# Start-up reordering, half-major layout of the residual stream, and a reworked RMS scaling in the feed-forward blocks

A Trainium2 kernel in Tile, reviewed for correctness before it was run.

## The reference

~~~python
import jax, jax.numpy as jnp
from jax import lax
import numpy as np
D_MODEL = 1024
BATCH = 1
SEQ = 512
DEPTH = 2
D_FF = 2816
LRU_WIDTH = 1024
LRU_HEADS = 4
LRU_HEAD_DIM = LRU_WIDTH // LRU_HEADS
LRU_CONV = 4
LRU_PAD = (2, 1)
LRU_C = 8.0
SC_WIDTH = 512
SC_CONV = 3
SC_PAD = (1, 1)
SGU_WIDTH = 512
SGU_HEADS = 4
SGU_HEAD_DIM = SGU_WIDTH // SGU_HEADS
CHUNK = 128
N_BRANCH = 3
EPS = 1e-6
_PART = (LRU_WIDTH, LRU_WIDTH, SC_WIDTH, SC_WIDTH, SC_WIDTH,
         SGU_WIDTH, SGU_WIDTH, N_BRANCH * D_MODEL)
D_IN = sum(_PART)
SPLIT_POINTS = tuple(int(p) for p in np.cumsum(_PART)[:-1])
kernel_name = "hybrid_rglru_shortconv_sgu_encoder"
def rmsnorm(x, g):
    xf = x.astype(jnp.float32)
    y = xf * lax.rsqrt(jnp.mean(xf * xf, axis=-1, keepdims=True) + EPS)
    return y.astype(x.dtype) * g
def layernorm(x, g, b):
    xf = x.astype(jnp.float32)
    mu = jnp.mean(xf, axis=-1, keepdims=True)
    var = jnp.mean(jnp.square(xf - mu), axis=-1, keepdims=True)
    return ((xf - mu) * lax.rsqrt(var + EPS)).astype(x.dtype) * g + b
def swiglu(h, w_gate, w_up, w_down):
    return (jax.nn.silu(h @ w_gate) * (h @ w_up)) @ w_down
def depthwise_conv(x, w, pad):
    c = x.shape[-1]
    return lax.conv_general_dilated(
        x, w[:, None, :], window_strides=(1,), padding=[pad],
        dimension_numbers=("NWC", "WIO", "NWC"), feature_group_count=c)
def _lin_combine(left, right):
    a_l, b_l = left
    a_r, b_r = right
    return a_l * a_r, a_r * b_l + b_r
def rg_lru(x, w_a, b_a, w_x, b_x, lam, reverse):
    bsz, s, wdt = x.shape
    xh = x.reshape(bsz, s, LRU_HEADS, LRU_HEAD_DIM)
    r = jax.nn.sigmoid(jnp.einsum("bshd,hde->bshe", xh, w_a).reshape(bsz, s, wdt) + b_a)
    i = jax.nn.sigmoid(jnp.einsum("bshd,hde->bshe", xh, w_x).reshape(bsz, s, wdt) + b_x)
    log_a = (-LRU_C * jax.nn.softplus(-lam.astype(jnp.float32))) * r.astype(jnp.float32)
    a = jnp.exp(log_a)
    u = (i * x).astype(jnp.float32) * jnp.sqrt(-jnp.expm1(2.0 * log_a))
    _, h = lax.associative_scan(_lin_combine, (a, u), reverse=reverse, axis=1)
    return h.astype(x.dtype)
def spatial_gating(u, v, ln_g, ln_b, w_s, b_s):
    u = jax.nn.gelu(u)
    v = layernorm(jax.nn.gelu(v), ln_g, ln_b)
    bsz, s, _ = v.shape
    vc = v.reshape(bsz, s // CHUNK, CHUNK, SGU_HEADS, SGU_HEAD_DIM)
    mixed = jnp.einsum("gpq,bnqgc->bnpgc", w_s, vc) + b_s.T[:, :, None]
    return u * mixed.reshape(bsz, s, SGU_WIDTH)
def mixer_block(h, w_in, lru_conv_w, lru_conv_b, lru_wa, lru_ba, lru_wx, lru_bx,
                lru_lambda, lru_w_out, sc_conv_w, sc_w_out, sgu_ln_g, sgu_ln_b,
                sgu_w_s, sgu_b, sgu_w_out, w_o):
    z = h @ w_in
    lru_gate, lru_x, sc_b, sc_c, sc_x, sgu_u, sgu_v, merge = jnp.split(z, SPLIT_POINTS, axis=-1)
    xc = depthwise_conv(lru_x, lru_conv_w, LRU_PAD) + lru_conv_b
    h_fwd = rg_lru(xc, lru_wa[0], lru_ba[0], lru_wx[0], lru_bx[0], lru_lambda[0], reverse=False)
    h_bwd = rg_lru(xc, lru_wa[1], lru_ba[1], lru_wx[1], lru_bx[1], lru_lambda[1], reverse=True)
    y_a = ((h_fwd + h_bwd) * jax.nn.gelu(lru_gate)) @ lru_w_out
    y_b = (sc_b * depthwise_conv(sc_c * sc_x, sc_conv_w, SC_PAD)) @ sc_w_out
    y_c = spatial_gating(sgu_u, sgu_v, sgu_ln_g, sgu_ln_b, sgu_w_s, sgu_b) @ sgu_w_out
    g = jax.nn.sigmoid(merge).reshape(*merge.shape[:-1], N_BRANCH, D_MODEL)
    m = g[..., 0, :] * y_a + g[..., 1, :] * y_b + g[..., 2, :] * y_c
    return m @ w_o
def setup_inputs(seed: int = 0) -> dict:
    key = jax.random.key(seed)
    ks = iter(jax.random.split(key, 32))
    L, D, F = DEPTH, D_MODEL, D_FF
    def w(shape, fan_in):
        return jax.random.normal(next(ks), shape, jnp.float32) * (fan_in ** -0.5)
    def gain(shape):
        return 1.0 + 0.02 * jax.random.normal(next(ks), shape, jnp.float32)
    def bias(shape):
        return 0.02 * jax.random.normal(next(ks), shape, jnp.float32)
    a0 = jax.random.uniform(next(ks), (L, 2, LRU_WIDTH), jnp.float32, 0.9, 0.999)
    s0 = a0 ** (1.0 / LRU_C)
    lru_lambda = jnp.log(s0) - jnp.log1p(-s0)
    return {
        "x": jax.random.normal(next(ks), (BATCH, SEQ, D), jnp.float32),
        "ffn1_pre_g": gain((L, D)),
        "ffn1_w_gate": w((L, D, F), D),
        "ffn1_w_up": w((L, D, F), D),
        "ffn1_w_down": w((L, F, D), F),
        "ffn1_post_g": gain((L, D)),
        "mix_pre_g": gain((L, D)),
        "w_in": w((L, D, D_IN), D),
        "lru_conv_w": w((L, LRU_CONV, LRU_WIDTH), LRU_CONV),
        "lru_conv_b": bias((L, LRU_WIDTH)),
        "lru_wa": w((L, 2, LRU_HEADS, LRU_HEAD_DIM, LRU_HEAD_DIM), LRU_HEAD_DIM),
        "lru_ba": bias((L, 2, LRU_WIDTH)),
        "lru_wx": w((L, 2, LRU_HEADS, LRU_HEAD_DIM, LRU_HEAD_DIM), LRU_HEAD_DIM),
        "lru_bx": bias((L, 2, LRU_WIDTH)),
        "lru_lambda": lru_lambda,
        "lru_w_out": w((L, LRU_WIDTH, D), LRU_WIDTH),
        "sc_conv_w": w((L, SC_CONV, SC_WIDTH), SC_CONV),
        "sc_w_out": w((L, SC_WIDTH, D), SC_WIDTH),
        "sgu_ln_g": gain((L, SGU_WIDTH)),
        "sgu_ln_b": bias((L, SGU_WIDTH)),
        "sgu_w_s": w((L, SGU_HEADS, CHUNK, CHUNK), CHUNK),
        "sgu_b": bias((L, SGU_HEADS, CHUNK)),
        "sgu_w_out": w((L, SGU_WIDTH, D), SGU_WIDTH),
        "w_o": w((L, D, D), D),
        "mix_post_g": gain((L, D)),
        "ffn2_pre_g": gain((L, D)),
        "ffn2_w_gate": w((L, D, F), D),
        "ffn2_w_up": w((L, D, F), D),
        "ffn2_w_down": w((L, F, D), F),
        "ffn2_post_g": gain((L, D)),
    }
def reference(x, ffn1_pre_g, ffn1_w_gate, ffn1_w_up, ffn1_w_down, ffn1_post_g,
              mix_pre_g, w_in, lru_conv_w, lru_conv_b, lru_wa, lru_ba, lru_wx, lru_bx,
              lru_lambda, lru_w_out, sc_conv_w, sc_w_out, sgu_ln_g, sgu_ln_b,
              sgu_w_s, sgu_b, sgu_w_out, w_o, mix_post_g,
              ffn2_pre_g, ffn2_w_gate, ffn2_w_up, ffn2_w_down, ffn2_post_g):
    for l in range(DEPTH):
        f1 = swiglu(rmsnorm(x, ffn1_pre_g[l]), ffn1_w_gate[l], ffn1_w_up[l], ffn1_w_down[l])
        x = x + 0.5 * rmsnorm(f1, ffn1_post_g[l])
        mx = mixer_block(rmsnorm(x, mix_pre_g[l]), w_in[l], lru_conv_w[l], lru_conv_b[l],
                         lru_wa[l], lru_ba[l], lru_wx[l], lru_bx[l], lru_lambda[l],
                         lru_w_out[l], sc_conv_w[l], sc_w_out[l], sgu_ln_g[l], sgu_ln_b[l],
                         sgu_w_s[l], sgu_b[l], sgu_w_out[l], w_o[l])
        x = x + rmsnorm(mx, mix_post_g[l])
        f2 = swiglu(rmsnorm(x, ffn2_pre_g[l]), ffn2_w_gate[l], ffn2_w_up[l], ffn2_w_down[l])
        x = x + 0.5 * rmsnorm(f2, ffn2_post_g[l])
    return x
_first_inputs = setup_inputs
def setup_inputs(seed=0):
    import zlib
    import numpy as np
    out = dict(_first_inputs(seed))
    spreads = {}
    factors = {'ffn1_post_g': 2.987,
     'lru_ba': 64.0,
     'lru_bx': 57.195,
     'sgu_ln_g': 18.926,
     'sgu_ln_b': 17.671,
     'sgu_b': 17.719,
     'ffn2_pre_g': 3.929,
     'ffn2_post_g': 5.98,
     'mix_post_g': 3.2}
    for name, (base, spread) in spreads.items():
        noise = np.random.default_rng([zlib.crc32(name.encode()), seed]).standard_normal(out[name].shape)
        drawn = base * np.exp(spread * noise) if base else spread * noise
        out[name] = __import__('jax').numpy.asarray(drawn.astype(out[name].dtype))
    for name, factor in factors.items():
        out[name] = (out[name] * factor).astype(out[name].dtype)
    return out
_narrow_inputs = setup_inputs
def setup_inputs(seed=0):
    out = dict(_narrow_inputs(seed))
    wider = {'lru_conv_b': 4.11, 'lru_wa': 3.13, 'lru_ba': 3.51, 'lru_lambda': 3.05, 'ffn2_post_g': 3.3}
    for name, times in wider.items():
        mean = out[name].mean()
        out[name] = (mean + times * (out[name] - mean)).astype(out[name].dtype)
    return out
_drawn_inputs = setup_inputs
def setup_inputs(seed=0):
    import zlib
    import numpy as np
    out = dict(_drawn_inputs(seed))
    spreads = {}
    factors = {}
    for name, (base, spread) in spreads.items():
        noise = np.random.default_rng([zlib.crc32(name.encode()), seed]).standard_normal(out[name].shape)
        drawn = base * np.exp(spread * noise) if base else spread * noise
        out[name] = __import__('jax').numpy.asarray(drawn.astype(out[name].dtype))
    for name, factor in factors.items():
        out[name] = (out[name] * factor).astype(out[name].dtype)
    return out
~~~

## The kernel before

This version passed the check below.

~~~python
from contextlib import ExitStack
import numpy as np
import concourse.bass as bass
import concourse.tile as tile
from concourse import mybir
from concourse._compat import with_exitstack
F32 = mybir.dt.float32
F32R = mybir.dt.float32r
AF = mybir.ActivationFunctionType
ALU = mybir.AluOpType
PSUM = bass.MemoryType.PSUM
L = 2
ROOTS = "natural_log_exp_and_others"
P = 128
S = 512
D = 1024
KD = D // P
FF = 2816
HS = 256
GROUPS = (7, 7, 8)
SKEW = 3
AHEAD = 4
LEAD = 3
EPS = 1e-6
HALVES = (slice(0, HS), slice(HS, S))
FULL = slice(0, S)
O_GATE, O_LX, O_SB, O_SC, O_SX, O_U, O_V, O_M = 0, 1024, 2048, 2560, 3072, 3584, 4096, 4608
C_F1PRE, C_F1POST, C_MPRE, C_MPOST, C_F2PRE, C_F2POST = 0, 8, 16, 24, 32, 40
C_CW, C_CB, C_BA, C_BX, C_LAM, C_SCW = 48, 80, 88, 104, 120, 136
NC = 148
def plan():
    units = []
    for l in range(L):
        for f in (1, 2):
            if f == 2:
                units += [(("in", l, O_LX + 128 * c), 1024) for c in range(8)]
                units += [(("v", l, j), 1024) for j in range(4)]
                for t in range(4):
                    units += [(("in", l, o + 128 * t), 1024) for o in (O_SC, O_SX, O_SB)]
                units += [(("in", l, O_U + 128 * g), 1024) for g in range(4)]
                for i in range(4):
                    units.append((("br", "sc_w_out", l, 2 * i), 1024))
                    units += [(("in", l, O_M + 1024 + 128 * (2 * i + j)), 1024) for j in range(2)]
                for h in range(4):
                    units += [(("rg", l, h, d), 1024) for d in range(2)]
                    units += [(("in", l, O_GATE + 128 * (2 * h + j)), 1024) for j in range(2)]
                    units.append((("br", "sgu_w_out", l, 2 * h), 1024))
                    units += [(("in", l, O_M + 2048 + 128 * (2 * h + j)), 1024) for j in range(2)]
                for d in range(8):
                    units.append((("in", l, O_M + 128 * d), 1024))
                    units.append((("sq", "lru_w_out", l, d), 1024))
                units += [(("sq", "w_o", l, d), 1024) for d in range(8)]
            m0 = 0
            for g in GROUPS:
                for m in range(m0, m0 + g):
                    units += [((w, f, l, m), 1024) for w in ("gate", "up")]
                units += [(("down", f, l, m0, g, d), g * 128) for d in range(8)]
                m0 += g
    return units
def unit_array(key, a):
    kind = key[0]
    if kind == "in":
        _, l, c = key
        w = a["w_in"][l][:, c:c + 128]
    elif kind in ("gate", "up"):
        _, f, l, m = key
        w = a[f"ffn{f}_w_{kind}"][l][:, 128 * m:128 * m + 128]
    elif kind == "sq":
        _, n, l, d = key
        w = a[n][l][:, 128 * d:128 * d + 128]
    elif kind == "down":
        _, f, l, m0, g, d = key
        w = a[f"ffn{f}_w_down"][l][128 * m0:128 * (m0 + g), 128 * d:128 * d + 128]
    elif kind == "v":
        _, l, j = key
        w = a["w_in"][l][256 * j:256 * j + 256, O_V:O_V + 512]
    elif kind == "br":
        _, n, l, d = key
        w = a[n][l][:, 128 * d:128 * d + 256].reshape(4, P, 2, 128)
        return w.transpose(1, 2, 0, 3)
    elif kind == "rg":
        _, l, h, d = key
        w = np.stack([a["lru_wa"][l, d, h], a["lru_wx"][l, d, h]]).reshape(2, 2, P, 256)
        return w.transpose(2, 0, 1, 3)
    return w.reshape(-1, P, w.shape[-1]).transpose(1, 0, 2)
def per_channel(v):
    return v.reshape(-1, P).T
def layouts(a):
    units = plan()
    flat = np.empty(sum(n for _, n in units) * P, np.float32)
    o = 0
    for key, n in units:
        flat[o:o + P * n].reshape(P, n)[:] = unit_array(key, a).reshape(P, n)
        o += P * n
    cst = np.empty((P, L * NC), np.float32)
    for l in range(L):
        parts = [a[n][l] for n in ("ffn1_pre_g", "ffn1_post_g", "mix_pre_g", "mix_post_g", "ffn2_pre_g", "ffn2_post_g")]
        parts += [a["lru_conv_w"][l], a["lru_conv_b"][l], a["lru_ba"][l], a["lru_bx"][l], a["lru_lambda"][l], a["sc_conv_w"][l]]
        cst[:, l * NC:(l + 1) * NC] = np.concatenate([per_channel(v) for v in parts], axis=1)
    rows = np.stack([np.stack([a["sgu_ln_g"][l], a["sgu_ln_b"][l], a["sgu_b"][l].reshape(-1)]) for l in range(L)])
    ws = np.ascontiguousarray(a["sgu_w_s"].transpose(3, 0, 1, 2)).reshape(P, L * 512)
    xt = a["x"][0].T.reshape(KD, P, S).transpose(1, 0, 2)
    return {
        "xt": np.ascontiguousarray(xt), "cst": cst, "rows": rows.reshape(1, -1).copy(), "ws": ws, "wp": flat,
    }
class Weights:
    def __init__(self, nc, wp, raw_p, slot_p, ahead):
        self.nc, self.wp, self.raw_p, self.slot_p = nc, wp, raw_p, slot_p
        self.units = plan()
        self.loaded, self.n, self.used, self.off, self.ahead = 0, 0, 0, 0, ahead
        self.raw = []
        self.ready = {}
    def load(self):
        n = self.units[self.loaded][1]
        raw = self.raw_p.tile([P, 1024], F32, tag="raw", name="raw")[:, :n]
        self.nc.sync.dma_start(out=raw, in_=self.wp[self.off:self.off + P * n].rearrange("(p n) -> p n", p=P))
        self.raw.append(raw)
        self.loaded += 1
        self.off += P * n
    def prep(self):
        if not self.raw:
            self.load()
        raw, n = self.raw.pop(0), self.units[self.n][1]
        w = self.slot_p.tile([P, 2, 1024], F32R, tag="slot", name="w")
        hi, lo = w[:, 0, :n], w[:, 1, :n]
        high = self.nc.scalar.activation(out=hi, in_=raw, func=AF.Copy)
        low = self.nc.vector.tensor_tensor(out=lo, in0=raw, in1=hi.bitcast(F32), op=ALU.subtract)
        self.ready[self.n] = w
        self.n += 1
        return high, low
    def take(self, key):
        assert self.units[self.used][0] == key, (self.units[self.used], key)
        while self.n < len(self.units) and self.n <= self.used + self.ahead:
            self.prep()
        self.used += 1
        return self.ready.pop(self.used - 1)
@with_exitstack
def trunk(ctx: ExitStack, tc: tile.TileContext, xt: bass.AP, cst: bass.AP, rows: bass.AP, ws: bass.AP, wp: bass.AP, out: bass.AP):
    nc = tc.nc
    const = ctx.enter_context(tc.tile_pool(name="const", bufs=1))
    slot_p = ctx.enter_context(tc.tile_pool(name="slots", bufs=21))
    raw_p = ctx.enter_context(tc.tile_pool(name="raws", bufs=3))
    tmp = ctx.enter_context(tc.tile_pool(name="tmp", bufs=12))
    row_p = ctx.enter_context(tc.tile_pool(name="rowp", bufs=1))
    ps_p = ctx.enter_context(tc.tile_pool(name="psp", bufs=7, space=PSUM))
    st_p = ctx.enter_context(tc.tile_pool(name="stp", bufs=1, space=PSUM))
    def t2(name, dt=F32):
        return tmp.tile([P, S], dt, tag="t2", name=name)
    def bank(name="ps"):
        return ps_p.tile([P, S], F32, tag="ps", name=name)
    def pairs(name, n):
        tiles = []
        def at(k, part, ts=FULL):
            while len(tiles) <= k // 2:
                tiles.append(slot_p.tile([P, 2, 2, S], F32R, tag="slot", name=name))
            return tiles[k // 2][:, k % 2, part, ts]
        return at
    wt = Weights(nc, wp, raw_p, slot_p, ahead=AHEAD)
    x = [slot_p.tile([P, 4, S], F32, tag="slot", name="x") for _ in range(2)]
    c = const.tile([P, L * NC], F32, name="c")
    nc.sync.dma_start(out=c, in_=cst)
    for ts in HALVES:
        for k in range(0, KD, 2):
            nc.sync.dma_start(out=x[k // 4][:, k % 4:k % 4 + 2, ts], in_=xt[:, k:k + 2, ts])
            if ts is HALVES[0] and k in (2, 6):
                wt.load()
    nc.scalar.preload_act_table_set(ROOTS)
    ones = const.tile([P, P], F32, name="ones")
    nc.vector.memset(ones, 1.0 / D)
    def col(l, j):
        return c[:, l * NC + j:l * NC + j + 1]
    def after(a, b):
        tc.add_manual_dep(a.ins, b.ins.name, mybir.DependencyInfo(mybir.DependencyClass.NoSync, mybir.DependencyReason.DATA), reason="table set")
    def halved():
        for l in range(L):
            for j in (C_F1POST, C_F2POST):
                v = c[:, l * NC + j:l * NC + j + 8]
                nc.vector.tensor_scalar(out=v, in0=v, scalar1=0.5, scalar2=None, op0=ALU.mult)
    def derived(last):
        n = 16
        lam = const.tile([P, L, n], F32, name="lam")
        for l in range(L):
            v = nc.vector.tensor_copy(out=lam[:, l], in_=c[:, l * NC + C_LAM:l * NC + C_LAM + n])
            after(v, last)
        neg, s, w, w2, q = (const.tile([P, L, n], F32, name=f"d{i}") for i in range(5))
        nc.scalar.activation(out=s, in_=lam, func=AF.Abs)
        nc.scalar.activation(out=s, in_=s, func=AF.Sigmoid, scale=-1.0)
        nc.vector.tensor_scalar(out=neg, in0=lam, scalar1=-1.0, scalar2=0.0, op0=ALU.mult, op1=ALU.max)
        nc.vector.tensor_scalar(out=w, in0=s, scalar1=-1.0, scalar2=2.0, op0=ALU.mult, op1=ALU.add)
        nc.vector.reciprocal(out=w, in_=w)
        nc.vector.tensor_tensor(out=w, in0=w, in1=s, op=ALU.mult)
        nc.vector.tensor_tensor(out=w2, in0=w, in1=w, op=ALU.mult)
        terms = 9
        nc.vector.memset(q, 1.0 / (2 * terms - 1))
        for i in range(terms - 2, -1, -1):
            nc.vector.tensor_tensor(out=q, in0=q, in1=w2, op=ALU.mult)
            nc.vector.tensor_scalar(out=q, in0=q, scalar1=1.0 / (2 * i + 1), scalar2=None, op0=ALU.add)
        nc.vector.tensor_tensor(out=q, in0=q, in1=w, op=ALU.mult)
        nc.vector.scalar_tensor_tensor(out=q, in0=q, scalar=2.0, in1=neg, op0=ALU.mult, op1=ALU.add)
        pos = const.tile([P, L, n], F32, name="cpos")
        ngt = const.tile([P, L, n], F32, name="cneg")
        nc.vector.tensor_scalar(out=pos, in0=q, scalar1=8.0, scalar2=None, op0=ALU.mult)
        nc.vector.tensor_scalar(out=ngt, in0=q, scalar1=-8.0, scalar2=None, op0=ALU.mult)
        return pos, ngt
    later = []
    def mm3(ps, w_hi, w_lo, a_hi, a_lo, first, last):
        nc.tensor.matmul(out=ps, lhsT=w_hi, rhs=a_hi, start=first, stop=False)
        nc.tensor.matmul(out=ps, lhsT=w_hi, rhs=a_lo, start=False, stop=False)
        behind(nc.tensor.matmul(out=ps, lhsT=w_lo, rhs=a_hi, start=False, stop=last))
    def behind(mm):
        for wait in list(later):
            wait[0] -= 1
            if wait[0] <= 0:
                if wait[0] == 0:
                    after(wait[1], mm)
                later.remove(wait)
    def gemm(ps, w, a, n, ts=FULL, base=0, ks=None):
        for k in ks or range(n):
            o = base + 128 * k
            mm3(ps, w[:, 0, o:o + 128], w[:, 1, o:o + 128], a(k, 0, ts), a(k, 1, ts), k == 0, k == n - 1)
    def halfgemm(ps, w, a, n, ts, ks=None):
        for k in ks or range(n):
            o = 128 * k
            nc.tensor.matmul(out=ps.rearrange("p (a t) -> p a t", a=2), lhsT=w[:, 0, o:o + 128], rhs=a(k, slice(0, 2), ts), start=k == 0, stop=False)
            behind(nc.tensor.matmul(out=ps[:, :HS], lhsT=w[:, 1, o:o + 128], rhs=a(k, 0, ts), start=False, stop=k == n - 1))
    def fold(dst, ps):
        nc.scalar.activation(out=dst, in_=ps[:, HS:], func=AF.Copy)
        nc.vector.tensor_tensor(out=dst, in0=dst, in1=ps[:, :HS], op=ALU.add)
    def split(dst, k, src, ts=FULL):
        nc.scalar.activation(out=dst(k, 0, ts), in_=src, func=AF.Copy)
        nc.vector.tensor_tensor(out=dst(k, 1, ts), in0=src, in1=dst(k, 0, ts).bitcast(F32), op=ALU.subtract)
    def roots(anchor):
        load = nc.scalar.preload_act_table_set(ROOTS)
        after(load, anchor)
        return load
    def rstd(acc, r, load, steps):
        ps = st_p.tile([P, S], F32, tag="st", name="st")[:, :HS]
        mm = nc.tensor.matmul(out=ps, lhsT=ones, rhs=acc, start=True, stop=True)
        later.append([steps, mm])
        t = t2("rt")
        r0, sq = t[:, :HS], t[:, HS:]
        ln = nc.scalar.activation(out=r0, in_=ps, func=AF.Ln)
        if load is not None:
            after(ln, load)
        nc.scalar.activation(out=r0, in_=r0, func=AF.Exp, scale=-0.5)
        square = nc.scalar.activation(out=sq, in_=r0, func=AF.Square)
        nc.vector.scalar_tensor_tensor(out=sq, in0=sq, scalar=-0.5, in1=ps, op0=ALU.mult, op1=ALU.mult)
        nc.vector.scalar_tensor_tensor(out=r, in0=sq, scalar=1.5, in1=r0, op0=ALU.add, op1=ALU.mult)
        return square
    E8 = EPS * D / P
    PAIRS = [(k // 4, slice(k % 4, k % 4 + 2)) for k in range(0, KD, 2)]
    def bc(v):
        return v[:, None, :].to_broadcast([P, 2, HS])
    def post(fa, acc, ts, load, store):
        r = t2("r1")[:, :HS]
        rstd(acc[:, ts], r, load, 0 if store else 4 if ts is HALVES[0] else 9)
        for n, (i, js) in enumerate(PAIRS):
            f, xi = fa[i][:, js, ts], x[i][:, js, ts]
            nc.vector.tensor_tensor(out=f, in0=f, in1=bc(r), op=ALU.mult)
            nc.vector.tensor_tensor(out=xi, in0=xi, in1=f, op=ALU.add)
            if store:
                nc.sync.dma_start(out=out[:, 2 * n:2 * n + 2, ts], in_=xi)
    def cut(n, l, g, xn, ts, y):
        for k in (2 * n, 2 * n + 1):
            yk, gk = y[:, k % 2], col(l, g + k)
            nc.scalar.activation(out=xn(k, 0, ts), in_=yk, func=AF.Copy, scale=gk)
            nc.vector.scalar_tensor_tensor(out=xn(k, 1, ts), in0=yk, scalar=gk, in1=xn(k, 0, ts).bitcast(F32), op0=ALU.mult, op1=ALU.subtract)
    def scale(ts, scratch, r, steps, load=False):
        tot = scratch[0][:, 0:2, ts]
        for n, (i, js) in enumerate(PAIRS):
            sq = scratch[i][:, js, ts]
            last = nc.scalar.activation(out=sq, in_=x[i][:, js, ts], func=AF.Square)
            if n:
                nc.vector.tensor_tensor(out=tot, in0=tot, in1=sq, op=ALU.add)
        nc.vector.scalar_tensor_tensor(out=tot[:, 0], in0=tot[:, 0], scalar=E8, in1=tot[:, 1], op0=ALU.add, op1=ALU.add)
        return rstd(tot[:, 0], r, roots(last) if load else None, steps)
    def pre(l, g, xn, ts, scratch):
        r = t2("r2")[:, :HS]
        scale(ts, scratch, r, 36)
        for n, (i, js) in enumerate(PAIRS):
            y = scratch[i][:, js, ts]
            nc.vector.tensor_tensor(out=y, in0=x[i][:, js, ts], in1=bc(r), op=ALU.mult)
            cut(n, l, g, xn, ts, y)
    def ffn(l, f, xn, rn, fa, end, first):
        gp = C_F1POST if f == 1 else C_F2POST
        acc = t2("acc")
        m0 = 0
        def hidden(m, h, wg, wu, ts, n, first=None):
            pg, pu = bank("pg"), bank("pu")
            if n == S:
                gemm(pg, wg, xn, KD, ts)
                gemm(pu, wu, xn, KD, ts)
            else:
                both = t2("both")
                for w, a, b in ((wg, pg, both[:, :HS]), (wu, pu, both[:, HS:])):
                    halfgemm(a, w, xn, KD, ts)
                    fold(b, a)
                pg, pu = both[:, :HS], both[:, HS:]
            before = first and first()
            sg = t2("sg")
            nc.vector.tensor_tensor(out=sg[:, :n], in0=rn[:, ts], in1=pg, op=ALU.mult)
            silu = nc.scalar.activation(out=sg[:, :n], in_=sg[:, :n], func=AF.Silu)
            if before:
                after(silu, before)
            nc.vector.tensor_tensor(out=sg[:, :n], in0=sg[:, :n], in1=pu, op=ALU.mult)
            nc.vector.tensor_tensor(out=sg[:, :n], in0=sg[:, :n], in1=rn[:, ts], op=ALU.mult)
            split(h, m, sg[:, :n], ts)
        for gi, g in enumerate(GROUPS):
            h = pairs("h", g)
            skew = SKEW if gi == 0 else 0
            ws_ = []
            for m in range(skew):
                ws_.append((wt.take(("gate", f, l, m0 + m)), wt.take(("up", f, l, m0 + m))))
                hidden(m, h, *ws_[m], HALVES[0], HS, first if m == 0 else None)
            for m in range(skew):
                hidden(m, h, *ws_[m], HALVES[1], HS)
            for m in range(skew, g):
                hidden(m, h, wt.take(("gate", f, l, m0 + m)), wt.take(("up", f, l, m0 + m)), FULL, S)
            last = gi == len(GROUPS) - 1
            if not last:
                for d in range(8):
                    w = wt.take(("down", f, l, m0, g, d))
                    ps = bank("pd")
                    gemm(ps, w, h, g)
                    dst = fa[d // 4][:, d % 4, :]
                    if gi == 0:
                        nc.scalar.activation(out=dst, in_=ps, func=AF.Copy)
                    else:
                        add = nc.vector.tensor_tensor(out=dst, in0=dst, in1=ps, op=ALU.add)
                        if not decay:
                            decay.extend(derived(add))
            else:
                out_halves(l, gp, g, h, ("down", f, l, m0, g), fa, acc, True, end)
            m0 += g
    def out_halves(l, gp, g, h, key, fa, acc, add, end):
        ws_ = []
        for s, ts in enumerate(HALVES):
            early = []
            if s == 0:
                for d in range(LEAD):
                    ws_.append(wt.take(key + (d,)))
                    early.append(bank("po"))
                    halfgemm(early[d], ws_[d], h, g, ts, ks=range(g - 1))
                for d in range(LEAD):
                    halfgemm(early[d], ws_[d], h, g, ts, ks=[g - 1])
            for d in range(8):
                if d < len(early):
                    ps = early[d]
                else:
                    if s == 0:
                        ws_.append(wt.take(key + (d,)))
                    ps = bank("po")
                    halfgemm(ps, ws_[d], h, g, ts)
                dst = fa[d // 4][:, d % 4, ts]
                sq = acc[:, ts] if d == 0 else t2("sq")[:, :HS]
                if add:
                    nc.vector.tensor_tensor(out=dst, in0=dst, in1=ps[:, HS:], op=ALU.add)
                    nc.vector.tensor_tensor(out=dst, in0=dst, in1=ps[:, :HS], op=ALU.add)
                else:
                    fold(dst, ps)
                nc.scalar.activation(out=sq, in_=dst, func=AF.Square)
                cp = nc.scalar.activation(out=dst, in_=dst, func=AF.Copy, scale=col(l, gp + d))
                if s == 0 and d == 5:
                    load = roots(cp)
                if d == 1:
                    nc.vector.scalar_tensor_tensor(out=acc[:, ts], in0=acc[:, ts], scalar=E8, in1=sq, op0=ALU.add, op1=ALU.add)
                elif d > 1:
                    nc.vector.tensor_tensor(out=acc[:, ts], in0=acc[:, ts], in1=sq, op=ALU.add)
            end(s, acc, load if s == 0 else None)
    def mixer(l, xn, fa, end):
        rw = slot_p.tile([P, 4, 512], F32, tag="slot", name="rw")
        for i in range(3):
            o = (3 * l + i) * 512
            nc.sync.dma_start(out=rw[:, i], in_=rows[0:1, o:o + 512].to_broadcast([P, 512]))
        nc.sync.dma_start(out=rw[:, 3], in_=ws[:, 512 * l:512 * l + 512])
        lng, lnb, wsT = rw[:, 0], rw[:, 1], rw[:, 3]
        xraw = [slot_p.tile([P, 4, S], F32, tag="slot", name="xraw") for _ in range(2)]
        ws_ = []
        for s, ts in enumerate(HALVES):
            for ct in range(8):
                if s == 0:
                    ws_.append(wt.take(("in", l, O_LX + 128 * ct)))
                ps = bank("px")
                halfgemm(ps, ws_[ct], xn, KD, ts)
                fold(xraw[ct // 4][:, ct % 4, ts], ps)
        vn = slot_p.tile([P, 4, S], F32, tag="slot", name="vn")
        pv = [bank("pv") for _ in range(4)]
        for j in range(4):
            w = wt.take(("v", l, j))
            for n in range(4):
                tn = slice(128 * n, 128 * n + 128)
                for k in range(2):
                    kk = 2 * j + k
                    wk = slice(512 * k, 512 * k + 512)
                    first, last = kk == 0, kk == KD - 1
                    nc.tensor.matmul(out=pv[n], lhsT=xn(kk, 0, tn), rhs=w[:, 0, wk], start=first, stop=False)
                    nc.tensor.matmul(out=pv[n], lhsT=xn(kk, 0, tn), rhs=w[:, 1, wk], start=False, stop=False)
                    nc.tensor.matmul(out=pv[n], lhsT=xn(kk, 1, tn), rhs=w[:, 0, wk], start=False, stop=last)
        st = row_p.tile([P, 4, 6], F32, name="st")
        ag = row_p.tile([P, 4, 2], F32, name="ag")
        sd = row_p.tile([P, 4, 3], F32, name="sd")
        for n in range(4):
            nc.scalar.activation(out=vn[:, n], in_=pv[n], func=AF.Gelu_apprx_tanh)
            nc.vector.bn_stats(out=st[:, n], in_=vn[:, n])
            nc.vector.bn_aggr(out=ag[:, n], in_=st[:, n])
        var, s0, s1, s2 = ag[:, :, 1], sd[:, :, 0], sd[:, :, 1], sd[:, :, 2]
        nc.vector.tensor_scalar(out=s2, in0=var, scalar1=EPS, scalar2=None, op0=ALU.add)
        nc.scalar.activation(out=s0, in_=s2, func=AF.Sqrt)
        nc.vector.reciprocal(out=s0, in_=s0)
        nc.vector.tensor_tensor(out=s1, in0=s0, in1=s0, op=ALU.mult)
        nc.vector.scalar_tensor_tensor(out=s1, in0=s1, scalar=-0.5, in1=s2, op0=ALU.mult, op1=ALU.mult)
        nc.vector.scalar_tensor_tensor(out=s0, in0=s1, scalar=1.5, in1=s0, op0=ALU.add, op1=ALU.mult)
        for n in range(4):
            v = vn[:, n]
            nc.vector.tensor_scalar(out=v, in0=v, scalar1=ag[:, n, 0:1], scalar2=sd[:, n, 0:1], op0=ALU.subtract, op1=ALU.mult)
            nc.vector.tensor_tensor(out=v, in0=v, in1=lng, op=ALU.mult)
            nc.vector.tensor_tensor(out=v, in0=v, in1=lnb, op=ALU.add)
        xc = pairs("xc", 8)
        def conv(ct):
            src, dst = xraw[ct // 4][:, ct % 4, :], t2("conv")
            def w(k):
                return col(l, C_CW + 8 * k + ct)
            nc.vector.tensor_scalar(out=dst, in0=src, scalar1=w(2), scalar2=col(l, C_CB + ct), op0=ALU.mult, op1=ALU.add)
            for k, to, of in ((0, slice(2, S), slice(0, S - 2)), (1, slice(1, S), slice(0, S - 1)), (3, slice(0, S - 1), slice(1, S))):
                nc.vector.scalar_tensor_tensor(out=dst[:, to], in0=src[:, of], scalar=w(k), in1=dst[:, to], op0=ALU.mult, op1=ALU.add)
            split(xc, ct, dst)
        yb = pairs("yb", 4)
        for t in range(4):
            pc, px, pb = bank("pc"), bank("px"), bank("pb")
            gemm(pc, wt.take(("in", l, O_SC + 128 * t)), xn, KD)
            prod = t2("prod")
            nc.scalar.activation(out=prod, in_=pc, func=AF.Copy)
            gemm(px, wt.take(("in", l, O_SX + 128 * t)), xn, KD)
            conv(2 * t)
            nc.vector.tensor_tensor(out=prod, in0=prod, in1=px, op=ALU.mult)
            gemm(pb, wt.take(("in", l, O_SB + 128 * t)), xn, KD)
            conv(2 * t + 1)
            y = t2("ysc")
            def w(k):
                return col(l, C_SCW + 4 * k + t)
            nc.vector.tensor_scalar(out=y, in0=prod, scalar1=w(1), scalar2=None, op0=ALU.mult)
            nc.vector.scalar_tensor_tensor(out=y[:, 1:], in0=prod[:, :S - 1], scalar=w(0), in1=y[:, 1:], op0=ALU.mult, op1=ALU.add)
            nc.vector.scalar_tensor_tensor(out=y[:, :S - 1], in0=prod[:, 1:], scalar=w(2), in1=y[:, :S - 1], op0=ALU.mult, op1=ALU.add)
            nc.vector.tensor_tensor(out=y, in0=y, in1=pb, op=ALU.mult)
            split(yb, t, y)
        yc = pairs("yc", 4)
        for g in range(4):
            gs = slice(128 * g, 128 * g + 128)
            pu = bank("psu")
            gemm(pu, wt.take(("in", l, O_U + 128 * g)), xn, KD)
            u = t2("us")
            nc.scalar.activation(out=u, in_=pu, func=AF.Gelu_apprx_tanh)
            pm = bank("pm")
            for n in range(4):
                nc.tensor.matmul(out=pm[:, 128 * n:128 * n + 128], lhsT=vn[:, n, gs], rhs=wsT[:, gs], start=True, stop=True)
            mx = t2("mx")
            nc.vector.tensor_tensor(out=mx.rearrange("p (n q) -> p n q", n=4), in0=pm.rearrange("p (n q) -> p n q", n=4), in1=rw[:, 2:3, gs].to_broadcast([P, 4, 128]), op=ALU.add)
            nc.vector.tensor_tensor(out=mx, in0=mx, in1=u, op=ALU.mult)
            split(yc, g, mx)
        part = [slot_p.tile([P, 4, S], F32, tag="slot", name="part") for _ in range(2)]
        table = []
        def look(**k):
            op = nc.scalar.activation(**k)
            if table:
                after(op, table[-1])
            table.append(op)
        def merge(b, y, wn, d2):
            w = wt.take(("br", wn, l, d2))
            for d in (d2, d2 + 1):
                py = bank("py")
                gemm(py, w, y, 4, base=512 * (d - d2))
                pg = bank("pmg")
                gemm(pg, wt.take(("in", l, O_M + 1024 * b + 128 * d)), xn, KD)
                dst = part[d // 4][:, d % 4, :]
                sg = t2("sgm")
                look(out=sg, in_=pg, func=AF.Sigmoid)
                if b == 1:
                    nc.vector.tensor_tensor(out=dst, in0=sg, in1=py, op=ALU.mult)
                else:
                    nc.vector.tensor_tensor(out=sg, in0=sg, in1=py, op=ALU.mult)
                    nc.vector.tensor_tensor(out=dst, in0=dst, in1=sg, op=ALU.add)
        for d2 in range(0, 8, 2):
            merge(1, yb, "sc_w_out", d2)
        ya = pairs("ya", 8)
        both = [(d, j) for d in range(2) for j in range(2)]
        for h in range(4):
            r4, i4, t4 = (slot_p.tile([P, 4, S], F32, tag="slot", name=n) for n in ("r4", "i4", "t4"))
            xf = []
            for j in range(2):
                xf.append(t2("xf"))
                nc.vector.tensor_tensor(out=xf[j], in0=xc(2 * h + j, 0).bitcast(F32), in1=xc(2 * h + j, 1).bitcast(F32), op=ALU.add)
            for d in range(2):
                w = wt.take(("rg", l, h, d))
                for dst, bias, a in ((r4, C_BA, 0), (i4, C_BX, 1)):
                    for j in range(2):
                        cb = 8 * d + 2 * h + j
                        ps = bank("prg")
                        for k in range(2):
                            o = 512 * a + 256 * k + 128 * j
                            mm3(ps, w[:, 0, o:o + 128], w[:, 1, o:o + 128], xc(2 * h + k, 0), xc(2 * h + k, 1), k == 0, k == 1)
                        v = dst[:, 2 * d + j]
                        look(out=v, in_=ps, func=AF.Sigmoid, bias=col(l, bias + cb))
                        if a == 1:
                            nc.vector.tensor_tensor(out=v, in0=v, in1=xf[j], op=ALU.mult)
            pg = []
            for j in range(2):
                pg.append(bank("plg"))
                gemm(pg[j], wt.take(("in", l, O_GATE + 128 * (2 * h + j))), xn, KD)
            def decays(d, j, m):
                cb = 8 * d + 2 * h + j
                return decay[m][:, l, cb:cb + 1]
            for i, (d, j) in enumerate(both):
                look(out=t4[:, i], in_=r4[:, i], func=AF.Tanh, scale=decays(d, j, 0))
            for i, (d, j) in enumerate(both):
                look(out=r4[:, i], in_=r4[:, i], func=AF.Exp, scale=decays(d, j, 1))
                a2 = t2("a2")
                nc.vector.tensor_tensor(out=a2, in0=r4[:, i], in1=r4[:, i], op=ALU.mult)
                nc.vector.scalar_tensor_tensor(out=t4[:, i], in0=a2, scalar=1.0, in1=t4[:, i], op0=ALU.add, op1=ALU.mult)
            for i, (d, j) in enumerate(both):
                look(out=t4[:, i], in_=t4[:, i], func=AF.Sqrt)
                nc.vector.tensor_tensor(out=i4[:, i], in0=i4[:, i], in1=t4[:, i], op=ALU.mult)
                q = slice(None) if d == 0 else slice(None, None, -1)
                nc.vector.tensor_tensor_scan(out=t4[:, i][:, q], data0=r4[:, i][:, q], data1=i4[:, i][:, q], initial=0.0, op0=ALU.mult, op1=ALU.add)
            for j in range(2):
                gg = t2("gg")
                look(out=gg, in_=pg[j], func=AF.Gelu_apprx_tanh)
                nc.vector.tensor_tensor(out=t4[:, j], in0=t4[:, j], in1=t4[:, 2 + j], op=ALU.add)
                nc.vector.tensor_tensor(out=gg, in0=gg, in1=t4[:, j], op=ALU.mult)
                split(ya, 2 * h + j, gg)
            merge(2, yc, "sgu_w_out", 2 * h)
        mg = pairs("mg", 8)
        for d in range(8):
            pg, py = bank("pmg"), bank("py")
            gemm(pg, wt.take(("in", l, O_M + 128 * d)), xn, KD)
            sg = t2("sgm")
            look(out=sg, in_=pg, func=AF.Sigmoid)
            gemm(py, wt.take(("sq", "lru_w_out", l, d)), ya, KD)
            nc.vector.tensor_tensor(out=sg, in0=sg, in1=py, op=ALU.mult)
            nc.vector.tensor_tensor(out=sg, in0=sg, in1=part[d // 4][:, d % 4, :], op=ALU.add)
            split(mg, d, sg)
        acc = t2("acc")
        out_halves(l, C_MPOST, KD, mg, ("sq", "w_o", l), fa, acc, False, end)
    stages = [(l, s) for l in range(L) for s in range(3)]
    gains = (C_F1PRE, C_MPRE, C_F2PRE)
    def new_slots(name):
        return [slot_p.tile([P, 4, S], F32, tag="slot", name=name) for _ in range(2)]
    xn, rn = pairs("xn", 8), t2("rn")
    scratch = new_slots("scr")
    def cuts(l, g, xn, ts):
        for n, (i, js) in enumerate(PAIRS):
            cut(n, l, g, xn, ts, x[i][:, js, ts])
    for n, (i, js) in enumerate(PAIRS):
        cut(n, 0, gains[0], xn, HALVES[0], x[i][:, js, HALVES[0]])
        if n % 2:
            wt.prep()
    scale(HALVES[0], scratch, rn[:, HALVES[0]], 0)
    def rest():
        cuts(0, gains[0], xn, HALVES[1])
        root = scale(HALVES[1], scratch, rn[:, HALVES[1]], 0)
        halved()
        return root
    decay = []
    def chain(ts, acc, load, nxt, fa, box):
        post(fa, acc, ts, load, nxt is None)
        if nxt is not None:
            l, g = nxt[0], gains[nxt[1]]
            if "xn" not in box:
                box["xn"] = pairs("xn", 8)
                box["rn"] = t2("rn") if nxt[1] != 1 else None
            if nxt[1] == 1:
                pre(l, g, box["xn"], ts, fa)
            else:
                cuts(l, g, box["xn"], ts)
                scale(ts, fa, box["rn"][:, ts], 50)
    for i, (l, s) in enumerate(stages):
        fa = new_slots("fa")
        nxt = stages[i + 1] if i + 1 < len(stages) else None
        box = {}
        def end(half, acc, load, nxt=nxt, fa=fa, box=box):
            ts = HALVES[half]
            chain(ts, acc, load, nxt, fa, box)
        if s == 1:
            mixer(l, xn, fa, end)
        else:
            ffn(l, 1 if s == 0 else 2, xn, rn, fa, end, rest if i == 0 else None)
        xn, rn = box.get("xn"), box.get("rn")
def kernel(**inputs):
    import concourse.bacc as bacc
    from concourse.bass_utils import run_bass_kernel_spmd as run
    a = {k: np.asarray(v) for k, v in inputs.items()}
    arrays = layouts(a)
    nc = bacc.Bacc("TRN2", target_bir_lowering=False, num_devices=1)
    args = {n: nc.dram_tensor(n, v.shape, F32, kind="ExternalInput").ap() for n, v in arrays.items()}
    out = nc.dram_tensor("out", (P, KD, S), F32, kind="ExternalOutput").ap()
    with tile.TileContext(nc) as tc:
        trunk(tc, out=out, **args)
    r = run(nc, [arrays], core_ids=[0])
    o = r.results[0]["out"]
    return np.ascontiguousarray(o.transpose(2, 1, 0).reshape(1, S, D))
~~~

## The change

The change shortens the start of the kernel and removes work from the Vector engine. The input is stored half by half so that each load is contiguous, the first weight unit arrives and is split in two pieces, the constants go through the Scalar queue, dummy matmuls warm the PE, and GpSimd takes the first squares. In the feed-forward blocks the second multiply by `rn` is dropped, and the later RMS norm absorbs the missing factor through a per-token epsilon kept in `acc`. The mixer's first projection accumulates all three products in one PSUM region, so one Scalar copy evacuates it.

~~~diff
--- before.py
+++ after.py
@@ -20,8 +20,9 @@
 GROUPS = (7, 7, 8)
 SKEW = 3
 AHEAD = 4
 LEAD = 3
+WARM = 12
 EPS = 1e-6
 HALVES = (slice(0, HS), slice(HS, S))
 FULL = slice(0, S)
 O_GATE, O_LX, O_SB, O_SC, O_SX, O_U, O_V, O_M = 0, 1024, 2048, 2560, 3072, 3584, 4096, 4608
@@ -98,9 +99,9 @@
         parts += [a["lru_conv_w"][l], a["lru_conv_b"][l], a["lru_ba"][l], a["lru_bx"][l], a["lru_lambda"][l], a["sc_conv_w"][l]]
         cst[:, l * NC:(l + 1) * NC] = np.concatenate([per_channel(v) for v in parts], axis=1)
     rows = np.stack([np.stack([a["sgu_ln_g"][l], a["sgu_ln_b"][l], a["sgu_b"][l].reshape(-1)]) for l in range(L)])
     ws = np.ascontiguousarray(a["sgu_w_s"].transpose(3, 0, 1, 2)).reshape(P, L * 512)
-    xt = a["x"][0].T.reshape(KD, P, S).transpose(1, 0, 2)
+    xt = a["x"][0].T.reshape(KD, P, 2, HS).transpose(1, 2, 0, 3)
     return {
         "xt": np.ascontiguousarray(xt), "cst": cst, "rows": rows.reshape(1, -1).copy(), "ws": ws, "wp": flat,
     }
 class Weights:
@@ -109,32 +110,37 @@
         self.units = plan()
         self.loaded, self.n, self.used, self.off, self.ahead = 0, 0, 0, 0, ahead
         self.raw = []
         self.ready = {}
-    def load(self):
+    def load(self, pieces=1):
         n = self.units[self.loaded][1]
         raw = self.raw_p.tile([P, 1024], F32, tag="raw", name="raw")[:, :n]
-        self.nc.sync.dma_start(out=raw, in_=self.wp[self.off:self.off + P * n].rearrange("(p n) -> p n", p=P))
+        of = self.wp[self.off:self.off + P * n].rearrange("(p n) -> p n", p=P)
+        for i in range(pieces):
+            part = slice(n * i // pieces, n * (i + 1) // pieces)
+            self.nc.sync.dma_start(out=raw[:, part], in_=of[:, part])
         self.raw.append(raw)
         self.loaded += 1
         self.off += P * n
+    def cut(self, n, a=0, b=1):
+        if n not in self.ready:
+            if not self.raw:
+                self.load()
+            self.ready[n] = self.slot_p.tile([P, 2, 1024], F32R, tag="slot", name="w"), self.raw.pop(0)
+        w, raw = self.ready[n]
+        size = self.units[n][1]
+        part = slice(size * a // b, size * (a + 1) // b)
+        self.nc.scalar.activation(out=w[:, 0, part], in_=raw[:, part], func=AF.Copy)
+        self.nc.vector.tensor_tensor(out=w[:, 1, part], in0=raw[:, part], in1=w[:, 0, part].bitcast(F32), op=ALU.subtract)
     def prep(self):
-        if not self.raw:
-            self.load()
-        raw, n = self.raw.pop(0), self.units[self.n][1]
-        w = self.slot_p.tile([P, 2, 1024], F32R, tag="slot", name="w")
-        hi, lo = w[:, 0, :n], w[:, 1, :n]
-        high = self.nc.scalar.activation(out=hi, in_=raw, func=AF.Copy)
-        low = self.nc.vector.tensor_tensor(out=lo, in0=raw, in1=hi.bitcast(F32), op=ALU.subtract)
-        self.ready[self.n] = w
+        self.cut(self.n)
         self.n += 1
-        return high, low
     def take(self, key):
         assert self.units[self.used][0] == key, (self.units[self.used], key)
         while self.n < len(self.units) and self.n <= self.used + self.ahead:
             self.prep()
         self.used += 1
-        return self.ready.pop(self.used - 1)
+        return self.ready.pop(self.used - 1)[0]
 @with_exitstack
 def trunk(ctx: ExitStack, tc: tile.TileContext, xt: bass.AP, cst: bass.AP, rows: bass.AP, ws: bass.AP, wp: bass.AP, out: bass.AP):
     nc = tc.nc
     const = ctx.enter_context(tc.tile_pool(name="const", bufs=1))
@@ -155,19 +161,24 @@
                 tiles.append(slot_p.tile([P, 2, 2, S], F32R, tag="slot", name=name))
             return tiles[k // 2][:, k % 2, part, ts]
         return at
     wt = Weights(nc, wp, raw_p, slot_p, ahead=AHEAD)
-    x = [slot_p.tile([P, 4, S], F32, tag="slot", name="x") for _ in range(2)]
+    x_ = [slot_p.tile([P, 2, 4, HS], F32, tag="slot", name="x") for _ in range(2)]
+    def xs(i, js, ts):
+        return x_[i][:, HALVES.index(ts), js, :]
     c = const.tile([P, L * NC], F32, name="c")
-    nc.sync.dma_start(out=c, in_=cst)
-    for ts in HALVES:
+    nc.scalar.dma_start(out=c, in_=cst)
+    for h in range(2):
         for k in range(0, KD, 2):
-            nc.sync.dma_start(out=x[k // 4][:, k % 4:k % 4 + 2, ts], in_=xt[:, k:k + 2, ts])
-            if ts is HALVES[0] and k in (2, 6):
-                wt.load()
+            nc.sync.dma_start(out=x_[k // 4][:, h, k % 4:k % 4 + 2], in_=xt[:, h, k:k + 2])
+            if h == 0 and k in (0, 4, 6):
+                wt.load(2 if k == 0 else 1)
     nc.scalar.preload_act_table_set(ROOTS)
     ones = const.tile([P, P], F32, name="ones")
     nc.vector.memset(ones, 1.0 / D)
+    warm = st_p.tile([P, S], F32, tag="st", name="warm")
+    for i in range(WARM):
+        nc.tensor.matmul(out=warm[:, :P], lhsT=ones, rhs=ones, start=i == 0, stop=i == WARM - 1)
     def col(l, j):
         return c[:, l * NC + j:l * NC + j + 1]
     def after(a, b):
         tc.add_manual_dep(a.ins, b.ins.name, mybir.DependencyInfo(mybir.DependencyClass.NoSync, mybir.DependencyReason.DATA), reason="table set")
@@ -232,9 +243,9 @@
     def roots(anchor):
         load = nc.scalar.preload_act_table_set(ROOTS)
         after(load, anchor)
         return load
-    def rstd(acc, r, load, steps):
+    def rstd(acc, r, load, steps, eps=None):
         ps = st_p.tile([P, S], F32, tag="st", name="st")[:, :HS]
         mm = nc.tensor.matmul(out=ps, lhsT=ones, rhs=acc, start=True, stop=True)
         later.append([steps, mm])
         t = t2("rt")
@@ -245,8 +256,10 @@
         nc.scalar.activation(out=r0, in_=r0, func=AF.Exp, scale=-0.5)
         square = nc.scalar.activation(out=sq, in_=r0, func=AF.Square)
         nc.vector.scalar_tensor_tensor(out=sq, in0=sq, scalar=-0.5, in1=ps, op0=ALU.mult, op1=ALU.mult)
         nc.vector.scalar_tensor_tensor(out=r, in0=sq, scalar=1.5, in1=r0, op0=ALU.add, op1=ALU.mult)
+        if eps is not None:
+            nc.vector.tensor_scalar(out=eps, in0=ps, scalar1=E8, scalar2=None, op0=ALU.mult)
         return square
     E8 = EPS * D / P
     PAIRS = [(k // 4, slice(k % 4, k % 4 + 2)) for k in range(0, KD, 2)]
     def bc(v):
@@ -254,37 +267,39 @@
     def post(fa, acc, ts, load, store):
         r = t2("r1")[:, :HS]
         rstd(acc[:, ts], r, load, 0 if store else 4 if ts is HALVES[0] else 9)
         for n, (i, js) in enumerate(PAIRS):
-            f, xi = fa[i][:, js, ts], x[i][:, js, ts]
+            f, xi = fa[i][:, js, ts], xs(i, js, ts)
             nc.vector.tensor_tensor(out=f, in0=f, in1=bc(r), op=ALU.mult)
             nc.vector.tensor_tensor(out=xi, in0=xi, in1=f, op=ALU.add)
             if store:
-                nc.sync.dma_start(out=out[:, 2 * n:2 * n + 2, ts], in_=xi)
+                nc.sync.dma_start(out=out[:, HALVES.index(ts), 2 * n:2 * n + 2], in_=xi)
     def cut(n, l, g, xn, ts, y):
         for k in (2 * n, 2 * n + 1):
             yk, gk = y[:, k % 2], col(l, g + k)
             nc.scalar.activation(out=xn(k, 0, ts), in_=yk, func=AF.Copy, scale=gk)
             nc.vector.scalar_tensor_tensor(out=xn(k, 1, ts), in0=yk, scalar=gk, in1=xn(k, 0, ts).bitcast(F32), op0=ALU.mult, op1=ALU.subtract)
-    def scale(ts, scratch, r, steps, load=False):
+    def scale(ts, scratch, r, steps, load=False, first=False, eps=None):
         tot = scratch[0][:, 0:2, ts]
         for n, (i, js) in enumerate(PAIRS):
             sq = scratch[i][:, js, ts]
-            last = nc.scalar.activation(out=sq, in_=x[i][:, js, ts], func=AF.Square)
+            if first:
+                nc.gpsimd.tensor_tensor(out=sq, in0=xs(i, js, ts), in1=xs(i, js, ts), op=ALU.mult)
+            else:
+                last = nc.scalar.activation(out=sq, in_=xs(i, js, ts), func=AF.Square)
             if n:
                 nc.vector.tensor_tensor(out=tot, in0=tot, in1=sq, op=ALU.add)
         nc.vector.scalar_tensor_tensor(out=tot[:, 0], in0=tot[:, 0], scalar=E8, in1=tot[:, 1], op0=ALU.add, op1=ALU.add)
-        return rstd(tot[:, 0], r, roots(last) if load else None, steps)
+        return rstd(tot[:, 0], r, roots(last) if load else None, steps, eps)
     def pre(l, g, xn, ts, scratch):
         r = t2("r2")[:, :HS]
         scale(ts, scratch, r, 36)
         for n, (i, js) in enumerate(PAIRS):
             y = scratch[i][:, js, ts]
-            nc.vector.tensor_tensor(out=y, in0=x[i][:, js, ts], in1=bc(r), op=ALU.mult)
+            nc.vector.tensor_tensor(out=y, in0=xs(i, js, ts), in1=bc(r), op=ALU.mult)
             cut(n, l, g, xn, ts, y)
-    def ffn(l, f, xn, rn, fa, end, first):
+    def ffn(l, f, xn, rn, acc, fa, end, first):
         gp = C_F1POST if f == 1 else C_F2POST
-        acc = t2("acc")
         m0 = 0
         def hidden(m, h, wg, wu, ts, n, first=None):
             pg, pu = bank("pg"), bank("pu")
             if n == S:
@@ -302,9 +317,8 @@
             silu = nc.scalar.activation(out=sg[:, :n], in_=sg[:, :n], func=AF.Silu)
             if before:
                 after(silu, before)
             nc.vector.tensor_tensor(out=sg[:, :n], in0=sg[:, :n], in1=pu, op=ALU.mult)
-            nc.vector.tensor_tensor(out=sg[:, :n], in0=sg[:, :n], in1=rn[:, ts], op=ALU.mult)
             split(h, m, sg[:, :n], ts)
         for gi, g in enumerate(GROUPS):
             h = pairs("h", g)
             skew = SKEW if gi == 0 else 0
@@ -351,9 +365,9 @@
                         ws_.append(wt.take(key + (d,)))
                     ps = bank("po")
                     halfgemm(ps, ws_[d], h, g, ts)
                 dst = fa[d // 4][:, d % 4, ts]
-                sq = acc[:, ts] if d == 0 else t2("sq")[:, :HS]
+                sq = acc[:, ts] if d == 0 and not add else t2("sq")[:, :HS]
                 if add:
                     nc.vector.tensor_tensor(out=dst, in0=dst, in1=ps[:, HS:], op=ALU.add)
                     nc.vector.tensor_tensor(out=dst, in0=dst, in1=ps[:, :HS], op=ALU.add)
                 else:
@@ -361,11 +375,11 @@
                 nc.scalar.activation(out=sq, in_=dst, func=AF.Square)
                 cp = nc.scalar.activation(out=dst, in_=dst, func=AF.Copy, scale=col(l, gp + d))
                 if s == 0 and d == 5:
                     load = roots(cp)
-                if d == 1:
+                if d == 1 and not add:
                     nc.vector.scalar_tensor_tensor(out=acc[:, ts], in0=acc[:, ts], scalar=E8, in1=sq, op0=ALU.add, op1=ALU.add)
-                elif d > 1:
+                elif d > 0 or add:
                     nc.vector.tensor_tensor(out=acc[:, ts], in0=acc[:, ts], in1=sq, op=ALU.add)
             end(s, acc, load if s == 0 else None)
     def mixer(l, xn, fa, end):
         rw = slot_p.tile([P, 4, 512], F32, tag="slot", name="rw")
@@ -379,11 +393,11 @@
         for s, ts in enumerate(HALVES):
             for ct in range(8):
                 if s == 0:
                     ws_.append(wt.take(("in", l, O_LX + 128 * ct)))
-                ps = bank("px")
-                halfgemm(ps, ws_[ct], xn, KD, ts)
-                fold(xraw[ct // 4][:, ct % 4, ts], ps)
+                ps = bank("px")[:, :HS]
+                gemm(ps, ws_[ct], xn, KD, ts)
+                nc.scalar.activation(out=xraw[ct // 4][:, ct % 4, ts], in_=ps, func=AF.Copy)
         vn = slot_p.tile([P, 4, S], F32, tag="slot", name="vn")
         pv = [bank("pv") for _ in range(4)]
         for j in range(4):
             w = wt.take(("v", l, j))
@@ -543,21 +557,23 @@
     stages = [(l, s) for l in range(L) for s in range(3)]
     gains = (C_F1PRE, C_MPRE, C_F2PRE)
     def new_slots(name):
         return [slot_p.tile([P, 4, S], F32, tag="slot", name=name) for _ in range(2)]
-    xn, rn = pairs("xn", 8), t2("rn")
+    xn, rn, acc = pairs("xn", 8), t2("rn"), t2("acc")
     scratch = new_slots("scr")
     def cuts(l, g, xn, ts):
         for n, (i, js) in enumerate(PAIRS):
-            cut(n, l, g, xn, ts, x[i][:, js, ts])
+            cut(n, l, g, xn, ts, xs(i, js, ts))
     for n, (i, js) in enumerate(PAIRS):
-        cut(n, 0, gains[0], xn, HALVES[0], x[i][:, js, HALVES[0]])
-        if n % 2:
-            wt.prep()
-    scale(HALVES[0], scratch, rn[:, HALVES[0]], 0)
+        cut(n, 0, gains[0], xn, HALVES[0], xs(i, js, HALVES[0]))
+        if n < 2:
+            wt.cut(0, n, 2)
+    wt.n = 1
+    wt.prep()
+    scale(HALVES[0], scratch, rn[:, HALVES[0]], 0, first=True, eps=acc[:, HALVES[0]])
     def rest():
         cuts(0, gains[0], xn, HALVES[1])
-        root = scale(HALVES[1], scratch, rn[:, HALVES[1]], 0)
+        root = scale(HALVES[1], scratch, rn[:, HALVES[1]], 0, eps=acc[:, HALVES[1]])
         halved()
         return root
     decay = []
     def chain(ts, acc, load, nxt, fa, box):
@@ -565,14 +581,15 @@
         if nxt is not None:
             l, g = nxt[0], gains[nxt[1]]
             if "xn" not in box:
                 box["xn"] = pairs("xn", 8)
-                box["rn"] = t2("rn") if nxt[1] != 1 else None
+                if nxt[1] != 1:
+                    box["rn"], box["acc"] = t2("rn"), t2("acc")
             if nxt[1] == 1:
                 pre(l, g, box["xn"], ts, fa)
             else:
                 cuts(l, g, box["xn"], ts)
-                scale(ts, fa, box["rn"][:, ts], 50)
+                scale(ts, fa, box["rn"][:, ts], 50, eps=box["acc"][:, ts])
     for i, (l, s) in enumerate(stages):
         fa = new_slots("fa")
         nxt = stages[i + 1] if i + 1 < len(stages) else None
         box = {}
@@ -581,19 +598,19 @@
             chain(ts, acc, load, nxt, fa, box)
         if s == 1:
             mixer(l, xn, fa, end)
         else:
-            ffn(l, 1 if s == 0 else 2, xn, rn, fa, end, rest if i == 0 else None)
-        xn, rn = box.get("xn"), box.get("rn")
+            ffn(l, 1 if s == 0 else 2, xn, rn, acc, fa, end, rest if i == 0 else None)
+        xn, rn, acc = box.get("xn"), box.get("rn"), box.get("acc")
 def kernel(**inputs):
     import concourse.bacc as bacc
     from concourse.bass_utils import run_bass_kernel_spmd as run
     a = {k: np.asarray(v) for k, v in inputs.items()}
     arrays = layouts(a)
     nc = bacc.Bacc("TRN2", target_bir_lowering=False, num_devices=1)
     args = {n: nc.dram_tensor(n, v.shape, F32, kind="ExternalInput").ap() for n, v in arrays.items()}
-    out = nc.dram_tensor("out", (P, KD, S), F32, kind="ExternalOutput").ap()
+    out = nc.dram_tensor("out", (P, 2, KD, HS), F32, kind="ExternalOutput").ap()
     with tile.TileContext(nc) as tc:
         trunk(tc, out=out, **args)
     r = run(nc, [arrays], core_ids=[0])
     o = r.results[0]["out"]
-    return np.ascontiguousarray(o.transpose(2, 1, 0).reshape(1, S, D))
+    return np.ascontiguousarray(o.transpose(1, 3, 2, 0).reshape(1, S, D))
~~~

## The check

The check is the build for the chip, then a run in the instruction-level simulator with its race detector on. The run must end, and the outputs must be finite and agree with the reference within bounds. The ways it can end:

A. it passes
B. a data race: two accesses to the same memory (SBUF, PSUM or DRAM) that nothing orders, a PSUM bank conflict among them
C. a semaphore race: a wait that different increments can meet, or an increment or clear that is not ordered with a wait and can change what the wait sees
D. deadlock or hang: instructions wait on each other for ever, whether the build finds the cycle, the simulator stops, or the run times out
E. NaN or inf turns up in an output or on the way
F. wrong values: finite, but they differ from the reference by more than the check allows
G. a read of memory that was never written or still holds another tile's data, or an access out of bounds
H. the build refuses the kernel: no space, an operand or instruction that the hardware rules do not allow, or a check of the builder such as low-precision accumulation
I. the chip stops the program with an error

## The review, before the run

**Algebra of the dropped multiply.** Riskiest for values. Without `rn`, the hidden value is silu(rn·pg)·pu, so the block output is f' = f/rn. Then f/sqrt(mean f² + eps) equals f'/sqrt(mean f'² + eps/rn²), and eps/rn² = eps·(mean x² + eps).

In `rstd`, `ps` is the sum over 128 partitions of (squares + E8)/1024. E8 = EPS·1024/128, so `ps` = mean x² + EPS. `scalar1=E8` puts E8·ps in every partition of `acc`, and the later ones-matmul turns that into EPS·ps, as required.

In `out_halves` with `add`, every d, including 0, squares into a fresh tile and adds it to `acc`. The E8 constant is added only under `d == 1 and not add`. The mixer path is unchanged, with `sq = acc[:, ts]` at d = 0. Epsilon is counted once on each path.

**Lifetime of `acc`.** Both halves are written before they are read. Half 0 is written by the preamble or by `chain(0)`, and half 1 by `rest` or `chain(1)`. `rest` uses the closure's `acc` during stage 0, before it is rebound. A mixer makes its own `acc`, and `box` supplies a new pair only when `nxt[1] != 1`.

**The `t2` pool, 12 slots.** This deserves the least trust, because `acc` now lives through a whole feed-forward block. At ffn2→ffn1 the long-lived tiles are the old `acc`, the new `rn` and the new `acc`. At mixer→ffn2 they are the mixer's `acc` plus the new pair. Three of 12 leaves nine for temporaries that drain.

The delayed matmul in `scale(..., 50)` holds back the first write of `rt`, and of `rn` and `acc` behind it. For half 0, step 50 falls in d = 6 of the second half's 64 k-steps. Those PSUM banks are freed by the two adds into `fa`, or by `fold` in the mixer, and neither needs a `t2` tile. For half 1, three half-width hidden tiles take 48 steps and six banks, and step 50 is k = 1 of the next gate in the seventh bank. That fit is exact, but the change does not alter it, and `acc` already has its slot by then.

**Step counts in the mixer.** `mm3` calls `behind` once per k, as `halfgemm` did, so 36 still lands at ct = 4. About 20 of 21 `slot` tiles are in use there: 2 x, 4 xn, 2 fa, 1 rw, 2 xraw, 9 weights. The same as before.

**Weights.** Three early loads fill three `raw` buffers. Unit 0 is cut in two 512-column pieces, then `wt.n = 1` and `prep` cuts unit 1. `take` continues at unit 2, and unit 3's load waits for unit 0's buffer. `self.off` still advances once per unit. `take` unpacks the tuple with `[0]`.

**PSUM.** `warm` uses the single `st` bank first. Its 12 matmuls open with start and close with stop on initialised `ones`. The next `st` tile starts its own group on the same engine. Seven plus one banks remains eight. The LX product uses 256 columns of one bank, with one start and one stop.

**GpSimd.** Its operands are `scratch` and `x_`, both SBUF; the Trainium skill's GPSIMD Engine Reference rules out PSUM for it. Each square reads DMA'd data and writes regions the Vector engine reads under tracked dependencies. `last` is undefined with `first=True`, but `load` is False, so it is not evaluated.

**Layout.** `xt` is [P, 2, KD, HS], and both sides of each load are [P, 2, 256]. The output has the same form, and `transpose(1, 3, 2, 0)` gives token-major [2, 256, 8, 128]. `HALVES.index(ts)` compares slices by value and always receives a half. No use of the old `x[...]` survives.

**Space and the constants.** Tile sizes are unchanged. The Scalar queue is a legal hardware DMA issuer by the Trainium skill's DMA: Bandwidth & Descriptors, and reads of `c` depend on that load.

**Numerics.** The rescaled f' stays in a moderate fp32 range, and the hi/lo split is relative.

Chances: A 89%, B 1%, C 1%, D 4%, E 0.5%, F 2%, G 1%, H 1%, I 0.5%.

Forecast: A.

## The result

The version passed the check. It also gave the right result on a Trainium2 chip.

## Why

**The missing factor.** After the change a hidden value is silu(rn·pg)·pu. The first multiply, `in0=rn[:, ts], in1=pg`, stays in front of the Silu, where a scale cannot be moved past the function. The dropped multiply scales a whole token, and the down product sums over channels, so the block output is the old one divided by `rn`.

The norm in `post` cancels that factor if its epsilon is divided by rn². In `rstd`, `ps` is mean x² + EPS, because E8 = 8·EPS and the matmul sums 128 partitions with weight 1/1024. `nc.vector.tensor_scalar(out=eps, in0=ps, scalar1=E8, ...)` puts E8·ps in each partition of `acc`, and the next ones-matmul makes EPS·ps of it. `rn` is 1/sqrt(ps), so this is the epsilon needed.

**One seed, eight additions.** In `out_halves` three conditions must agree:

- `sq = acc[:, ts] if d == 0 and not add`
- `if d == 1 and not add`
- `elif d > 0 or add`

With the old form of the first beside the new form of the last, d = 0 would square into `acc` and then add `acc` to itself. Block 0 would count twice and `r` would be about 6% low for blocks of equal weight (not run).

**Lifetime of `acc` and slot order.** `acc` now takes its `t2` slot at its first epsilon write, which comes before its feed-forward block in code order, and keeps it through the block. Old `acc`, new `rn` and new `acc` make three long-lived tiles out of 12.

The `rt` tile of `scale(..., 50)` cannot be written until its matmul, which follows the 50th counted step. Tiles of the same tag that come later in the code wait behind it.

- For half 0, the 50th step is in d = 6 of half 1 of the output product. In a feed-forward block each bank is freed by two adds into `fa`; in the mixer `fold` frees it into `fa`. Neither needs a `t2` tile.
- For half 1, the three `hidden` calls on half 0 take 48 steps and six banks, whose `both` tiles come after `rt`. Step 50 is in the seventh bank. A delay above 56 would need an eighth bank from a pool of seven (not run).

**Weights.** The loop calls `wt.cut(0, 0, 2)` and `wt.cut(0, 1, 2)`, covering columns 0–511 and 512–1023. Then `wt.n = 1` lets `prep` cut unit 1. The three early loads fit `bufs=3`, and the fourth comes after unit 0's cuts in code order. Without `[0]` in `take`, callers would index a tuple and the build would stop (not run).

**Layout.** Token h·256 + t and channel 128k + p sit at [p, h, k, t] in `xt` and in `out`, and at [p, h, k % 4, t] of `x_[k // 4]`. `transpose(1, 3, 2, 0)` restores token, then channel. The old `transpose(2, 1, 0)` names three axes for a four-axis array and would raise an error (not run).

**PSUM.** `warm` has no reader, and its matmuls run on the engine that opens the next `st` tile with `start=True`. The extra read of `ps` by the epsilon write is one more tracked accessor before that bank is released. The LX product is one accumulation group in 256 columns, so a single copy replaces `fold`.

**Not settled.** The epsilon is small beside mean f'² for inputs of this size, so the pass says little about its exact value. A lost or doubled epsilon alone might also have passed. No variant with a part left out was run, so the slot and bank margins rest on counting.

## On a chip

The result reports a right output on a Trainium2 chip, so for that run correctness is not left open. A simulator pass by itself does not show whether the 12 warm-up matmuls gain time: the Trainium skill's TensorE page gives about 3.4 µs of activity in a free-running window before the clock rises, and no timing is shown here.

## The review in hindsight

The forecast was right. The deciding step was the derivation that f' = f/rn turns eps into eps·(mean x² + eps), followed by the check that `ps` times `E8` gives this after the ones-matmul and that it is "counted once on each path". That closed the one place where the change alters the formula rather than the schedule, the layout or the order of rounding.

The second useful step was counting the held-back `rt` against banks: 48 steps in six banks, with step 50 in the seventh. It rightly noted that this fit was there before the change.

One small gap: in the feed-forward path d = 0 now takes a `t2` tile for `sq` where it used to write into `acc`. The review names the fresh tile in the algebra but does not list it in the slot count, where it is one of the temporaries that drain. It does no harm, because PSUM banks there are freed by the adds into `dst`, before `sq` is needed.

## What to carry to other kernels

When a per-token scale is moved past a norm, derive what the norm's epsilon must become, then check that the accumulator is seeded once and every later term is added once on each path. A pass on ordinary inputs barely tests the epsilon, so the algebra has to carry that part. When a tile's life is lengthened in a rotating pool, recount the slots, and recount the PSUM banks pinned behind any first write that is deliberately delayed.
